# A change to a kernel

A Trainium2 kernel in raw Bass. Each change is traced through the code before it is run; then its result is given, and at the end why.

## The inputs

From the reference program:

~~~python
D_MODEL = 1024
BATCH = 1
SEQ = 512
DEPTH = 2
HEAD_DIM = 64
N_HEADS = D_MODEL // HEAD_DIM
BRANCH_WIDTH = N_HEADS * HEAD_DIM
N_MIXERS = 2
DILATED_PAIRS = ((128, 1), (512, 4), (2048, 16))
N_DIL_GROUPS = len(DILATED_PAIRS)
T5_BUCKETS = 32
T5_MAX_DISTANCE = 1024
GRID_W = 64
NA_ROWS = 8
NA_COLS = 16
NA_COL_BLOCK = 16
NA_SLAB = NA_COL_BLOCK + NA_COLS
RMS_EPS = 1e-6
NEG_INF = -1e30
N_A_LAYERS = (DEPTH + N_MIXERS - 1) // N_MIXERS
N_B_LAYERS = DEPTH // N_MIXERS
A_IN_COLS = N_DIL_GROUPS * 3 * BRANCH_WIDTH + BRANCH_WIDTH
B_IN_COLS = 4 * BRANCH_WIDTH
DEPTH_2 = 1
RWKV_HEADS = 8
RWKV_HEAD_DIM = 64
RWKV_WIDTH = RWKV_HEADS * RWKV_HEAD_DIM
DECAY_LORA = 64
ICLR_LORA = 64
GN_EPS = 64e-5
ATT_HEADS = 8
ATT_HEAD_DIM = 64
ATT_WIDTH = ATT_HEADS * ATT_HEAD_DIM
KV_LATENT = 128
IDX_HEADS = 8
IDX_HEAD_DIM = 64
TOPK_MAX = 256
Q_BLOCK = 128
NUM_BUCKETS = 32
MAX_DISTANCE = 128
NORM_EPS = 1e-6
N_SHIFT = 3 * RWKV_WIDTH + DECAY_LORA + ICLR_LORA
def setup_inputs(seed=0):
    out = dict(first_inputs(seed))
    for name, value in second_inputs(seed + 1).items():
        if name != "x":
            out[name + "_2"] = value
    return out
def setup_inputs(seed=0):
    import zlib
    import numpy as np
    out = dict(_drawn_inputs(seed))
    spreads = {}
    factors = {'norm_gain': 8.0,
     'a_q_gain': 8.0,
     'a_k_gain': 8.0,
     't5_bias': 8.0,
     'b_q_gain': 8.0,
     'b_k_gain': 8.0,
     'b_rpb': 7.016,
     'ada_b_2': 5.012,
     'norm_g_2': 4.584,
     'w2_2': 7.31,
     'a0_2': 2.811,
     'k_k_2': 49.984,
     'k_a_2': 4.95,
     'lnx_g_2': 64.0,
     'lnx_b_2': 200.0,
     'kv_norm_g_2': 24.944,
     'w_uk_2': 3.067,
     'rel_bias_2': 42.914,
     'w0_2': 3.783}
    for name, (base, spread) in spreads.items():
        noise = np.random.default_rng([zlib.crc32(name.encode()), seed]).standard_normal(out[name].shape)
        drawn = base * np.exp(spread * noise) if base else spread * noise
        out[name] = __import__('jax').numpy.asarray(drawn.astype(out[name].dtype))
    for name, factor in factors.items():
        out[name] = (out[name] * factor).astype(out[name].dtype)
    return out
~~~

## The kernel

This version passes the check below. Parts that the changes do not touch are left out, as marked.

~~~python
from contextlib import ExitStack
import numpy as np
import concourse.bass as bass
from concourse import mybir
F32 = mybir.dt.float32
F32R = mybir.dt.float32r
ALU = mybir.AluOpType
ACT = mybir.ActivationFunctionType
P = 128
SEQ = 512
D = 1024
KT = D // P
# ... lines 13 to 16 left out
MODS = 3 * KT
ADA_SLOTS = 3
# ... lines 19 to 24 stand in the diff
T5_BUCKETS = 32
REL = 256
# ... lines 27 to 35 left out
LINE = 16
NCH = SEQ // CH
LEVELS = 6
# ... lines 39 to 110 left out
    T.held = []
# ... lines 112 to 114 left out
def stage_in(nc, T, I, next_src):
    with ExitStack() as ctx:
        sb = lambda n, s: ctx.enter_context(nc.sbuf_tensor(n, s, F32))
        sem = lambda n: T.sem(n)
# ... lines 119 to 137 left out
        s_wh, s_wl = sem("si_w_high"), sem("si_w_low")
# ... lines 139 to 257 left out
def split_product(nc, out, lh, ll, rh, rl, first, last):
    nc.tensor.matmul(out, lh, rl, start=first, stop=False)
    nc.tensor.matmul(out, ll, rh, start=False, stop=False)
    return nc.tensor.matmul(out, lh, rh, start=False, stop=last)
def first_block(I, L, j):
    w_in = I[L.w_in][0].rearrange("(k p) n -> p k n", p=P)
# ... lines 264 to 267 left out
        for out, wh, wl in zip(outs, high, low):
# ... lines 269 to 272 left out
        for out, wh in zip(outs, high):
# ... lines 274 to 276 left out
def attention_layer(nc, T, I, L):
# ... lines 278 to 281 left out
    NR = NQK + (2 if L.turn_v else 1)
# ... lines 283 to 287 left out
    STEPS = PAIRS * ROWS
    VW = G * P
    name = L.name
    w_in = I[L.w_in][0].rearrange("(k p) n -> p k n", p=P)
    w_out = I[L.w_out][0].rearrange("(k p) n -> p k n", p=P)
    X, Y, HH, HL = L.x, L.y, T.HH, T.HL
# ... lines 294 to 311 left out
    T.slot0 = (slot0 + N_RING) % RING
# ... lines 313 to 331 left out
    def high(i):
        return wh[:, i] if i < RING else wvh[:, i - RING]
    def low(i):
        return wl[:, i] if i < RING else wvl[:, i - RING]
    def block_src(b):
        if b[0] == "next":
            return L.next_src(b[1])
        if b[0] == "v":
            c0 = L.w_cols(NR + b[2], b[1])
# ... lines 341 to 346 left out
    with ExitStack() as ctx:
        sb = lambda n, s: ctx.enter_context(nc.sbuf_tensor(f"{name}_{n}", s, F32))
        pb = lambda n, s: ctx.enter_context(nc.psum_tensor(f"{name}_{n}", s, F32))
        rb = lambda n, s: ctx.enter_context(nc.sbuf_tensor(f"{name}_{n}", s, F32R))
        sem = lambda n: T.sem(f"{name}_{n}")
        raw = sb("w_raw", [P, RAW, KT, P])
        wh, wl = T.wh, T.wl
# ... lines 354 to 362 left out
        bias = sb("bias", [P, BH, L.bias_cols])
# ... lines 364 to 396 left out
        s_wh, s_wl = sem("w_high"), sem("w_low")
        s_hh, s_yh = sem("h_high"), sem("y_high")
        s_yl = sem("y_low")
# ... lines 400 to 404 left out
        s_proj, s_pf = sem("projected"), sem("proj_free")
# ... lines 406 to 410 left out
        s_exp = sem("probs_ready")
        s_Ta, s_Tb, s_pa, s_pbk = sem("turned_a"), sem("turned_b"), sem("pt_a"), sem("pt_b")
        s_O, s_rc, s_pn = sem("o_ready"), sem("inv_ready"), sem("probs_normal")
        s_y = sem("y_kept")
# ... lines 415 to 436 left out
        def _(pe):
# ... lines 438 to 491 left out
            def turn(t, h):
# ... lines 493 to 503 left out
                for c in range(n):
                    bank, c0 = L.turn_at(h, c)
# ... lines 506 to 510 left out
            def apply_v(t):
# ... lines 512 to 517 left out
                bank, c0 = L.o_at(t)
# ... lines 519 to 550 left out
            slots = [slot_of(("ring", u)) for u in range(2)]
# ... lines 552 to 605 left out
        def _(act):
# ... lines 607 to 650 left out
            def exps(t, h):
# ... lines 652 to 659 left out
                nc.scalar.activation(into[:, h, 0:n], logits[:, h, 0:n], ACT.Exp, scale=-1.0,
                                     bias=col(peak, 2 * h + 1), accum_out=col(total, h)).then_inc(s_exp, 1)
# ... lines 662 to 675 left out
            def keep_pt(t, h):
# ... lines 677 to 680 left out
                bank, c0 = L.turn_at(h, 0)
# ... lines 682 to 796 left out
        def _(dve):
# ... lines 798 to 835 left out
            def soft_peak(t, h):
# ... lines 837 to 846 left out
                first, last = col(peak, 2 * h), col(peak, 2 * h + 1)
# ... lines 848 to 867 left out
            def keep_pt(t, h):
# ... lines 869 to 873 left out
                bank, c0 = L.turn_at(h, n0)
# ... lines 875 to 879 left out
            def keep_y(t):
                p, r = divmod(t, ROWS)
                bank, c0 = L.o_at(t)
# ... lines 883 to 961 left out
    L.w_in, L.w_out = "a_w_in", "a_w_out"
# ... lines 963 to 992 left out
def layer_b(T, I):
    L = Space()
    L.name, L.index, L.groups = "b", 1, 1
    L.w_in, L.w_out = "b_w_in", "b_w_out"
# ... lines 997 to 1022 left out
        v = lambda a: a.rearrange("p (c r) -> p c r", c=64, r=8)
        return o, v(psum), v(x)
# ... lines 1025 to 1036 stand in the diff
        for dst, src in self.blocks[n]:
            eng.dma_start(dst(self.tile[:, n % self.slots]), src).then_inc(self.sems[n % self.slots], 16)
    def wait(self, eng, n):
        eng.wait_ge(self.sems[n % self.slots], self.value[n])
    def at(self, n):
        return self.tile[:, n % self.slots]
def whole(w):
    return w
C_COLS = dict(pr=0, pk=512, pv=1024, wdad=1536, za=1664, q=2176, ckv=2688, zb=2816, qi=3328, ki=3840, wi=3904,
              ga=3912, gb=4936)
# ... lines 1047 to 1052 stand in the diff
W0, A0, KK, KA, RK, LG, LB, OMKA = range(8)
S_PLAN = [(kind, TILE0[kind] + j, C_COLS[kind] + j * P) for kind in ("q", "wdad", "pr", "pk", "pv")
          for j in range(1 if kind == "wdad" else 4)]
def modulated_projections(nc, T, I):
    X, HH, HL = T.X0, T.HH, T.HL
    with ExitStack() as ctx:
        sb = lambda n, s: ctx.enter_context(nc.sbuf_tensor(f"m_{n}", s, F32))
        pb = lambda n, s: ctx.enter_context(nc.psum_tensor(f"m_{n}", s, F32))
        sem = lambda n: T.sem(f"m_{n}")
        rb = lambda n, s: ctx.enter_context(nc.sbuf_tensor(f"m_{n}", s, F32R))
        wt = sb("wt", [P, 6, KT, P])
        wh, wl = T.wh, T.wl
# ... lines 1065 to 1074 left out
        ps = pb("proj", [P, 4, 512])
# ... lines 1076 to 1081 left out
        s_proj, s_take = sem("projected"), sem("taken")
        s_hh, s_wh, s_wl, s_wi = sem("h_high"), sem("w_high"), sem("w_low"), sem("wwi_split")
        s_lsq, s_lss, s_lr = sem("lat_sq"), sem("lat_ss"), sem("lat_r")
        w_in = I["w_in_2"][0].rearrange("(k p) n -> p k n", p=P)
        blocks = []
        plan = [(kind, tile) for kind, tile, _ in M_PLAN]
        for kind, _, c0 in M_PLAN:
# ... lines 1089 to 1093 left out
        ring = Ring(nc, T, "m", wt, blocks)
        NU = len(plan)
        slot0 = T.slot0
        slot = lambda u: (slot0 + u) % RING
        T.slot0 = (slot0 + NU) % RING
# ... lines 1099 to 1101 left out
        def _(sp):
            for n in range(PRE, len(blocks)):
                ring.load(sp, n)
            with nc.allow_non_contiguous_dma(reason="per-feature vectors, once"):
                sp.dma_start(latg[:, :], I["kv_norm_g_2"][0].rearrange("(d o) -> d o", o=1)).then_inc(s_latg, 16)
                sp.dma_start(wwi[:, :, :], w_in[:, :, C_COLS["wi"]:C_COLS["wi"] + 8]).then_inc(s_wwi, 16)
            sp.dma_start(T.wuk, I["w_uk_2"][0].rearrange("c h d -> c (h d)")).then_inc(T.s_kvw, 16)
            sp.dma_start(T.wuv, I["w_uv_2"][0].rearrange("c h d -> c (h d)")).then_inc(T.s_kvw, 16)
            for u in range(S_RAW):
                c0 = S_PLAN[u][2]
# ... lines 1112 to 1219 left out
def sparse_attention(nc, T, I):
    QI, KI, Q, LAT = TILE0["qi"], TILE0["ki"], TILE0["q"], TILE0["ckv"]
    AH, HP = 8, 4
    STEPS = 4 * HP
# ... lines 1224 to 1226 left out
    with ExitStack() as ctx:
        sb = lambda n, s: ctx.enter_context(nc.sbuf_tensor(f"s_{n}", s, F32))
        pb = lambda n, s: ctx.enter_context(nc.psum_tensor(f"s_{n}", s, F32))
        sem = lambda n: T.sem(f"s_{n}")
# ... lines 1231 to 1236 left out
        wh, wl = T.wh, T.wl
        now, before = sb("now", [P, 2, SEQ]), T.Y[:, 2:4, :]
# ... lines 1239 to 1252 left out
        s_S, s_l, s_exp, s_rc, s_pn, s_T, s_pt, s_O, s_y = (
            sem(n) for n in ("scores", "logits", "probs", "inv", "probs_normal", "turned", "pt", "o", "y_kept"))
        s_mu, s_onemu, s_wh, s_wl = sem("mu"), sem("one_minus_mu"), sem("w_high"), sem("w_low")
        s_wr = T.s_wr
        s_proj, s_pt_k, s_mix, s_zero = sem("projected"), sem("parts_kept"), sem("mixed"), sem("zero")
        w_in = I["w_in_2"][0].rearrange("(k p) n -> p k n", p=P)
        plan = S_PLAN
        NU = len(plan)
        slot0 = T.slot0
        slot = lambda u: (slot0 + u) % RING
        T.slot0 = (slot0 + NU) % RING
        issue = [3] * (NI - 1) + [7]
        rest, slots = NU * KT - sum(issue), 2 * STEPS + 1
# ... lines 1266 to 1277 left out
        def _(sp):
# ... lines 1279 to 1288 left out
            for u in range(RAW, NU):
                c0 = plan[u][2]
# ... lines 1291 to 1296 left out
        def _(pe):
# ... lines 1298 to 1307 left out
            stepped = 0
# ... lines 1309 to 1372 left out
        def _(act):
# ... lines 1374 to 1378 left out
            def take(u):
                kind, tile, _ = plan[u]
# ... lines 1381 to 1385 left out
                else:
# ... lines 1387 to 1393 left out
                    nc.scalar.activation(before[:, n % 2, 1:SEQ], src[:, 0:SEQ - 1], ACT.Copy,
                                         scale=col(mu, tile)).then_inc(s_pt_k, 1)
# ... lines 1396 to 1493 left out
        def _(dve):
# ... lines 1495 to 1528 left out
            def soft_peak(t, h):
                i, j = divmod(t, HP)
                w = (i + 1) * P
                if i == 0:
                    bias = table[:, 2 * j + h, 512 - w:512]
                else:
                    dve.wait_ge(s_bm, 2 * (t - HP) + h + 1)
                    bias = bm[:, h, 0:w]
# ... lines 1537 to 1541 left out
            def invert(t, h):
# ... lines 1543 to 1545 left out
                nc.vector.reciprocal(col(inv, h), col(total, h)).then_inc(s_rc, 1)
            def keep_y(t):
                i, j = divmod(t, HP)
                dve.wait_ge(s_O, t + 1)
                nc.vector.tensor_copy(T.Y[:, 4 + j, i * P:(i + 1) * P][:, ::-1], ps_o[:, t % 2, 0:P]).then_inc(s_y, 1)
# ... lines 1551 to 1571 left out
def recurrent(nc, T, I, next_src):
    NP = 4
# ... lines 1574 to 1576 left out
    STEPS = [("mt", "s"), ("m0", "v"), ("nt", "v"), ("pq", "v"), ("bt", "s"), ("kt", "s"), ("z1", "s"), ("vt", "s"),
# ... lines 1578 to 1584 left out
    BANKS = 4
# ... lines 1586 to 1589 left out
    with ExitStack() as ctx:
        sb = lambda n, s: ctx.enter_context(nc.sbuf_tensor(f"r_{n}", s, F32))
        pb = lambda n, s: ctx.enter_context(nc.psum_tensor(f"r_{n}", s, F32))
        sem = lambda n: T.sem(f"r_{n}")
# ... lines 1594 to 1596 left out
        ml = sb("ml", [P, LEVELS - 1, NCH, CH])
# ... lines 1598 to 1600 left out
        t = [sb(f"t{n}", [P, SEQ]) for n in range(6)] + [T.rn, sb("t7", [P, SEQ])]
        gn = sb("gn", [P, 2, SEQ])
# ... lines 1603 to 1615 stand in the diff
        s_take = {"v": sem("taken_v"), "s": sem("taken_s")}
        s_x0, s_xt0, s_ml = sem("x0"), sem("xt0"), sem("levels_masked")
# ... lines 1618 to 1644 left out
        def taken(p, name, half):
            i = where[name]
            e = STEPS[i][1]
            ahead = sum(HB for _, x in STEPS[:i] if x == e)
            return s_take[e], per[e] * p + ahead + half + 1
# ... lines 1650 to 1654 left out
        by_chunk = lambda x: x.rearrange("p (c n) -> p c n", n=CH)
        block = ctx.enter_context(nc.Block())
# ... lines 1657 to 1663 stand in the diff
        @block.tensor
        def _(pe):
            def prepare(p, part):
                if part == "first":
# ... lines 1668 to 1670 left out
                    for c in range(4):
                        cs = slice(c * P, (c + 1) * P)
                        mw = nc.tensor.matmul(ps_e[:, cs], wl[0:HD, p * P:(p + 1) * P], T.rw[0:HD, WA, cs], start=True,
# ... lines 1674 to 1687 left out
            def matrices(p, i, half):
# ... lines 1689 to 1692 left out
                if n >= BANKS:
                    j = n - BANKS
                    pe.wait_ge(*taken(j // (HB * NS), STEPS[j // HB % NS][0], j % HB))
# ... lines 1696 to 1706 left out
                if name[0] == "z":
                    pe.wait_ge(s_ml, MASKED * p + int(name[1]) + (2 if name[1] != "1" else 0))
                    if name[1] != "1":
                        pe.wait_ge(*taken(p, f"x{int(name[1]) - 1}", half))
                if name[0] == "x":
                    pe.wait_ge(*taken(p, "z" + name[1], half))
                    if name == "x1":
                        pe.wait_ge(s_ml, MASKED * p + 3)
                    else:
                        pe.wait_ge(*taken(p, f"y{int(name[1]) - 1}", half))
                if name[0] == "y":
                    pe.wait_ge(*taken(p, "z" + name[1], half))
                    if name[1] == str(LEVELS - 1):
                        pe.wait_ge(*taken(p, f"y{LEVELS - 2}", half))
# ... lines 1721 to 1750 left out
            def carry(p, c, phase):
# ... lines 1752 to 1754 left out
                if phase == "w":
                    if c == 0:
                        pe.wait_ge(*taken(p, "nt", 1))
                        pe.wait_ge(*taken(p, "vt", 1))
# ... lines 1759 to 1766 left out
                if phase == "u":
                    if c == 0:
                        pe.wait_ge(*taken(p, f"y{LEVELS - 1}", 1))
# ... lines 1770 to 1774 left out
                if phase == "h":
                    if c == 0:
                        pe.wait_ge(*taken(p, "kt", 1))
                        pe.wait_ge(*taken(p, "pq", 1))
# ... lines 1779 to 1800 left out
            def group_norm(p, part):
                if part == "mean":
                    pe.wait_ge(s_yk, NCH * (p + 1))
                    if p + 3 < NP:
                        pe.wait_ge(s_es, scaled(p + 3, "e_a"))
                    if p:
                        pe.wait_ge(s_gs, 4 * (p - 1) + 3)
                    nc.tensor.matmul(ps_g[:, :], T.pair_ones, T.Y[:, p, :], start=True, stop=True).then_inc(s_gn, 1)
# ... lines 1809 to 1814 stand in the diff
                for i in range(NS):
                    for half in range(HB):
                        matrices(p, i, half)
                        if p:
                            for c, phase in slot_phases[HB * i + half]:
                                carry(p - 1, c, phase)
                    for q, x in parts_at(p, i):
                        prepare(q, x)
                    for x in norms_at(p, i):
                        group_norm(p - 2, x)
            for c, phase in PHASES:
# ... lines 1826 to 1833 stand in the diff
            def level(p, n):
                g.tensor_tensor(ml[:, n - 1, :, :], mt[:, :, :], levels[:, n, :].unsqueeze(1).to_broadcast([P, NCH, CH]),
                                ALU.mult).then_inc(s_ml, 1)
            def start_inverse(p):
# ... lines 1838 to 1842 left out
                g.tensor_tensor(XT[:, p % 2, :, :], XT[:, p % 2, :, :], eye.unsqueeze(1).to_broadcast([P, NCH, CH]),
                                ALU.add).then_inc(s_ml, 1)
            def prepare(p, name):
# ... lines 1846 to 1850 left out
                if name == "ka":
# ... lines 1852 to 1854 left out
                    g.tensor_scalar(t[7][:, :], t[2][:, :], vec[:, KA, p:p + 1], vec[:, OMKA, p:p + 1], ALU.mult,
                                    ALU.add).then_inc(s_pl, 1)
# ... lines 1857 to 1859 left out
                if name == "l_after":
# ... lines 1861 to 1863 left out
                    g.tensor_tensor(by_chunk(t[4][:, :]), run[:, :, CH - 1:CH].to_broadcast([P, NCH, CH]), run,
                                    ALU.subtract).then_inc(s_pl, 1)
# ... lines 1866 to 1891 left out
            for p in range(NP):
# ... lines 1893 to 1895 left out
                for half in range(HB):
                    pool.wait_ge(*taken(p, "mt", half))
# ... lines 1898 to 1907 left out
                level(p, 4)
                nxt("l_after")
# ... lines 1910 to 1920 stand in the diff
            def prepare(p, part):
                e = lambda out, x, f, **k: nc.scalar.activation(out, x, f, **k).then_inc(s_es, 1)
                if part == "first":
# ... lines 1924 to 1926 left out
                    e(t[3][:, :], T.rw[:, PK + p, :], ACT.Copy, scale=vec[:, KK, p:p + 1])
# ... lines 1928 to 1962 left out
            def take(p, i, half):
# ... lines 1964 to 1980 left out
                nc.scalar.activation(out, src, ACT.Copy).then_inc(s_take["s"], 1)
            def keep_w(p, c):
# ... lines 1983 to 1986 left out
                nc.scalar.activation(w1[:, c % 2, :], ps_c[:, 0:CH], ACT.Copy, scale=-1.0).then_inc(s_wk, 1)
            def keep_y(p, c):
                n = NCH * p + c
                act.wait_ge(s_ym, n + 1)
                nc.scalar.activation(T.Y[:, p, chunk(c)], ps_y[:, 0:CH], ACT.Copy).then_inc(s_yk, 1)
# ... lines 1992 to 1996 left out
            def group_norm(p, part):
                if part == "mean":
                    act.wait_ge(s_gn, 2 * p + 1)
                    if p:
                        act.wait_ge(s_gp, 3 * p)
                    nc.scalar.activation(gn[:, 0, :], ps_g[:, :], ACT.Copy, scale=1.0 / HD).then_inc(s_gs, 1)
                if part == "centre":
                    act.wait_ge(s_gp, 3 * p + 1)
                    nc.scalar.activation(gn[:, 1, :], T.Y[:, p, :], ACT.Square).then_inc(s_gs, 1)
                if part == "variance":
                    act.wait_ge(s_gn, 2 * p + 2)
                    act.wait_ge(s_geps, 1)
                    nc.scalar.activation(gn[:, 0, :], ps_g[:, :], ACT.Ln, scale=1.0 / HD, bias=geps[:, 0:1]).then_inc(s_gs, 1)
                    act.wait_ge(s_gs, 4 * p + 3)
                    nc.scalar.activation(gn[:, 0, :], gn[:, 0, :], ACT.Exp, scale=-0.5).then_inc(s_gs, 1)
            for x in ("first", "sigma0", "root", "before", "whole", "after", "weighted"):
                prepare(0, x)
            for p in range(NP):
                for i in range(NS):
                    for half in range(HB):
                        take(p, i, half)
                        if p:
                            for c, phase in slot_phases[HB * i + half]:
                                carry(p - 1, c, phase)
                    for q, x in parts_at(p, i):
                        prepare(q, x)
                    for x in norms_at(p, i):
                        group_norm(p - 2, x)
            for c, phase in PHASES:
                carry(NP - 1, c, phase)
                if phase == "w" and c in (0, 1, 3):
# ... lines 2028 to 2033 stand in the diff
                v = nc.vector
                if part[:5] == "sigma":
                    n = int(part[5])
                    if n == 0:
                        dve.wait_ge(s_es, scaled(p, "e_w"))
                        v.tensor_scalar(t[0][:, :], t[0][:, :], 1.0, None, ALU.add).then_inc(s_ev, 1)
                        dve.wait_ge(s_ev, veced(p, "one_w"))
                    cs = slice(n * SEQ // SIG, (n + 1) * SEQ // SIG)
                    v.reciprocal(t[0][:, cs], t[0][:, cs]).then_inc(s_piece if n < SIG - 1 else s_ev, 1)
# ... lines 2043 to 2047 left out
                if part == "scan":
# ... lines 2049 to 2055 left out
                    v.tensor_tensor_scan(t[1][:, :], reset, t[0][:, :], 0.0, ALU.mult, ALU.add).then_inc(s_ev, 1)
# ... lines 2057 to 2059 left out
                    v.tensor_tensor(t[6][:, :], t[1][:, :], t[0][:, :], ALU.subtract).then_inc(s_ev, 1)
# ... lines 2061 to 2078 left out
            def take(p, i, half):
# ... lines 2080 to 2103 left out
                elif name[0] == "y":
                    nc.vector.tensor_tensor(XT[:, d, cs, :], src, XT[:, d, cs, :], ALU.add).then_inc(done, 1)
# ... lines 2106 to 2111 left out
            def keep_h(p, c):
# ... lines 2113 to 2118 left out
                nc.vector.scalar_tensor_tensor(out=hs[:, (c + 1) % 2, :], in0=hs[:, c % 2, :], scalar=dwc[:, p % 3, c:c + 1],
                                               in1=ps_c[:, 2 * CH:3 * CH], op0=ALU.mult, op1=ALU.add).then_inc(s_h, 1)
# ... lines 2121 to 2129 left out
            def group_norm(p, part):
                if part == "centre":
                    dve.wait_ge(s_gs, 4 * p + 1)
                    dve.wait_ge(s_yk, NCH * (p + 1))
                    nc.vector.tensor_tensor(T.Y[:, p, :], T.Y[:, p, :], gn[:, 0, :], ALU.subtract).then_inc(s_gp, 1)
                if part == "scale":
                    dve.wait_ge(s_gs, 4 * p + 4)
                    dve.wait_ge(s_gn, 2 * p + 2)
                    nc.vector.scalar_tensor_tensor(out=gn[:, 0, :], in0=T.Y[:, p, :], scalar=vec[:, LG, p:p + 1],
                                                   in1=gn[:, 0, :], op0=ALU.mult, op1=ALU.mult).then_inc(s_gp, 1)
                    dve.wait_ge(s_gp, 3 * p + 2)
                    nc.vector.scalar_tensor_tensor(out=T.Y[:, p, :], in0=gn[:, 0, :], scalar=vec[:, LB, p:p + 1],
                                                   in1=T.rw[:, PR + p, :], op0=ALU.add, op1=ALU.add).then_inc(s_gp, 1)
            for x in ("sigma0", "sigma1", "sigma2", "root", "sigma3", "scan", "kk", "b", "bm"):
                prepare(0, x)
            for p in range(NP):
                if p:
                    clear_state(p - 1)
                for i in range(NS):
                    for half in range(HB):
                        take(p, i, half)
                        if p:
                            for c, phase in slot_phases[HB * i + half]:
                                carry(p - 1, c, phase)
                    for q, x in parts_at(p, i):
                        prepare(q, x)
                    for x in norms_at(p, i):
                        group_norm(p - 2, x)
            clear_state(NP - 1)
            for c, phase in PHASES:
                carry(NP - 1, c, phase)
                if phase == "w" and c in (1, 4):
# ... lines 2162 to 2170 stand in the diff
        sem = lambda n: T.sem(f"f_{n}")
# ... lines 2172 to 2179 stand in the diff
        sig = sb("sig", [P, 2, SEQ])
        part = sb("part", [P, 2, SEQ])
        msum = sb("msum", [P, 2, SEQ])
        sq, rn = sb("sq", [P, 2, SEQ]), sb("rn", [P, LINE])
# ... lines 2184 to 2194 stand in the diff
        s_acc = sem("squares_added")
        s_norm = [sem("normal_dve"), sem("normal_act")]
# ... lines 2197 to 2199 left out
        w_in = I["w_in_2"][0].rearrange("(k p) n -> p k n", p=P)
        w_o = I["w_o_2"][0].rearrange("(k p) n -> p k n", p=P)
        pa = I["w_pa_2"][0].rearrange("(k p) n -> p k n", p=P)
        pbw = I["w_pb_2"][0].rearrange("(k p) n -> p k n", p=P)
        blocks, plan = [], []
# ... lines 2205 to 2212 stand in the diff
            for n, base in enumerate((C_COLS["ga"], C_COLS["gb"])):
                plan.append(("g", n, block_of((whole, w_in[:, :, base + m * P:base + (m + 1) * P])), range(KT), (HH, HL)))
            b = block_of((lambda w: w[:, 0:4, :], pa[:, :, cols]), (lambda w: w[:, 4:8, :], pbw[:, :, cols]))
            plan.append(("branch", 0, b, range(0, 4), (YH, YL)))
# ... lines 2217 to 2233 stand in the diff
                sp.dma_start(out[0, r * P:(r + 1) * P, :], otok[:, r, :]).then_inc(s_out, 16)
            sp.wait_ge(s_out, 64)
        @block.tensor
        def _(pe):
# ... lines 2238 to 2244 left out
            def sum_tokens(x, k, first):
                if first:
                    pe.wait_ge(s_acc, k)
                    pe.wait_ge(s_take, len(plan) - len(plan) % BANKS - BANKS + 1)
                else:
                    pe.wait_ge(s_sq, k + 1)
                for r in range(4):
                    mm = nc.tensor.matmul(ss[:, r:r + 1], x[:, r * P:(r + 1) * P], T.ones[:, 0:1], start=(first and r == 0),
                                          stop=(r == 3 and not first))
# ... lines 2254 to 2261 stand in the diff
                    pe.wait_ge(s_yl, KT)
                for k in ks:
                    if kind == "out":
                        pe.wait_ge(s_ml, k + 1)
                    mm = split_product(nc, ps[n % BANKS][:, :], high(b)[:, k, :], low(b)[:, k, :],
                                       rh[:, k, :], rl[:, k, :], k == ks[0], k == ks[-1])
                mm.then_inc(s_proj, 1)
                if kind == "out" and j:
# ... lines 2270 to 2272 left out
            sum_tokens(sq[:, (KT - 1) % 2, :], KT - 1, False)
        @block.scalar
# ... lines 2275 to 2306 stand in the diff
                    nc.scalar.activation(MH[:, m, :], msum[:, m % 2, :], ACT.Copy).then_inc(s_mh, 1)
# ... lines 2308 to 2314 stand in the diff
            square(KT - 1)
            act.wait_ge(s_ss, 1)
            nc.scalar.activation(rn[:, 0:4], ss[:, 0:4], ACT.Ln, scale=1.0 / D, bias=T.eps[:, 0:1]).then_inc(s_ln, 1)
            act.wait_ge(s_ln, 1)
            nc.scalar.activation(rn[:, 0:4], rn[:, 0:4], ACT.Exp, scale=-0.5).then_inc(s_r, 1)
            act.wait_ge(s_r, 1)
            act.wait_ge(s_tok, KT)
            for r in (1, 3):
                nc.scalar.activation(otok[:, r, :], otok[:, r, :], ACT.Copy, scale=col(rn, r)).then_inc(s_norm[1], 1)
# ... lines 2324 to 2356 stand in the diff
            def keep_token_major(k):
                dve.wait_ge(s_turn, k + 1)
                nc.vector.tensor_copy(otok[:, :, k * P:(k + 1) * P],
                                      ps_t[k % 2][:, :].rearrange("p (r n) -> p r n", r=4)).then_inc(s_tok, 1)
            for n, (kind, j, *_) in enumerate(plan):
# ... lines 2362 to 2392 stand in the diff
                    if j == 0:
                        dve.wait_ge(s_small, 16)
                        dve.wait_ge(s_y, KT)
# ... lines 2396 to 2407 left out
def build(nc, I, out):
# ... lines 2409 to 2411 left out
    with ExitStack() as ctx:
        sb = lambda n, s: ctx.enter_context(nc.sbuf_tensor(n, s, F32))
        T = Space()
        T.held = []
        def sem(name):
            T.held.append(nc.alloc_semaphore(name=name))
            return T.held[-1]
        T.sem = sem
        T.stored = nc.alloc_semaphore(name="stored")
        T.s_kvw, T.s_tab = nc.alloc_semaphore(name="kv_weights"), nc.alloc_semaphore(name="rel_table")
        T.s_scr = nc.alloc_semaphore(name="tables_stored")
        T.s_rvec = nc.alloc_semaphore(name="rwkv_vectors")
        T.s_wr = [nc.alloc_semaphore(name=f"sparse_w{i}") for i in range(S_RAW)]
        T.consts = sb("consts", [P, CONST_COLS["all"][1]])
        part = lambda n: T.consts[:, CONST_COLS[n][0]:CONST_COLS[n][0] + CONST_COLS[n][1]]
        T.ident, T.ones, T.pair_ones = part("ident"), part("ones"), part("pair_ones")
        T.X0, T.Y = sb("X0", [P, KT, SEQ]), sb("Y", [P, KT, SEQ])
        T.HH, T.HL = (ctx.enter_context(nc.sbuf_tensor(n, [P, KT, SEQ], F32R)) for n in ("h_high", "h_low"))
        ctx.enter_context(nc.sbuf_tensor("edge", [P, LINE // 2], F32, side="right"))
        rings = ctx.enter_context(ExitStack())
        ring = lambda name, slots: rings.enter_context(nc.sbuf_tensor(name, [P, slots, KT, P], F32R, side="right"))
        T.wh, T.wl = ring("w_high", RING), ring("w_low", RING)
        T.slot0 = 0
        T.pair_ones_r = ctx.enter_context(nc.sbuf_tensor("pair_ones_r", [P, P], F32R))[:, :]
        T.eps = sb("eps", [P, LINE])
        T.norm_gain = sb("norm_gain", [P, 4, KT])
        T.rn = sb("rn", [P, SEQ])
        T.mod_lines = sb("mod", [P, 2 * LINE])
        T.mod, T.wi = T.mod_lines[:, 0:MODS], sb("wi", [P, 2 * LINE])
        T.causal = part("causal")
        a, b = layer_a(T, I), layer_b(T, I)
        w_in = I["w_in_2"][0].rearrange("(k p) n -> p k n", p=P)
# ... lines 2444 to 2451 left out
        with nc.sbuf_tensor("rwkv_in", [P, C_SHIFTED, SEQ], F32) as rw, \
                nc.sbuf_tensor("rwkv_w", [P, 512], F32) as T.rwl, nc.sbuf_tensor("rwkv_vec", [P, 8, 4], F32) as T.rvec:
            T.rw = rw
            with nc.sbuf_tensor("sparse_in", [P, C_TILES - C_SHIFTED, SEQ], F32) as sp_in, \
                    nc.sbuf_tensor("sparse_table", [P, 8, 512], F32) as T.table, \
                    nc.sbuf_tensor("sparse_w_raw", [P, S_RAW, KT, P], F32) as T.wraw:
                T.wuk, T.wuv = T.Y[:, 0, :], T.Y[:, 1, :]
                T.tile = lambda t: rw[:, t, :] if t < C_SHIFTED else sp_in[:, t - C_SHIFTED, :]
                modulated_projections(nc, T, I)
                retire(nc, T)
                sparse_attention(nc, T, I)
# ... lines 2463 to 2469 stand in the diff
    import numpy as _np
# ... lines 2471 to 2474 left out
    arrays, I = {}, {}
    for name, a in {**inputs, **SHAPE_CONSTANTS}.items():
        a = _np.ascontiguousarray(a)
        arrays[f"in_{name}_dram"] = a
        I[name] = nc.dram_tensor(f"in_{name}_dram", a.shape, _mybir.dt.from_np(a.dtype), kind="ExternalInput").ap()
# ... lines 2480 to 2483 left out
~~~

## The check

Each version is built for the chip and then run in the instruction-level simulator with its race detector on. The run must end, and the outputs must be finite and agree with the reference within bounds. A version can fail by a data race, a semaphore race, a deadlock, NaN or inf, wrong values, a read of memory that it has not written, or a refusal by the build. The simulator fills memory that was never written with NaN and refuses most reads of bytes that still belong to an earlier tile.

## Change 1, to the kernel above

~~~diff
--- before.py
+++ after.py
@@ -19,6 +19,7 @@
 BH = 3
 RING = 3
 PRE = 2
+ZU = 4
 NEG = -1e30
 HUGE = 3e38
 LN_EXP_SET = "natural_log_exp_and_others"
@@ -1025,12 +1026,12 @@
     L.reorder = reorder
     return L
 class Ring:
-    def __init__(self, nc, T, name, tile, blocks):
+    def __init__(self, nc, T, name, tile, blocks, first=PRE):
         self.slots, self.tile, self.blocks = tile.shape[1], tile, blocks
         self.sems = [T.sem(f"{name}_w{i}") for i in range(self.slots)]
         count, self.value = [0] * self.slots, []
         for n, pieces in enumerate(blocks):
-            if n >= PRE:
+            if n >= first:
                 count[n % self.slots] += 16 * len(pieces)
             self.value.append(count[n % self.slots])
     def load(self, eng, n):
@@ -1047,6 +1048,7 @@
 C_SHIFTED = 13
 TILE0 = dict(pr=0, pk=4, pv=8, wdad=12, q=13, ckv=17, qi=18, ki=22)
 C_TILES = 23
+Z_ORDER = (4, 5, 6, 7, 0, 1, 2, 3)
 GN_EPS = 64e-5
 M_PLAN = [(kind, TILE0[kind] + j, C_COLS[kind] + j * P) for kind in ("ckv", "qi", "ki") for j in range(4 if kind == "qi" else 1)]
 S_RAW = 3
@@ -1603,13 +1605,13 @@
         hs, w1, uu = (sb(n, [P, 2, CH]) for n in ("hs", "w1", "uu"))
         wl, vec = T.rwl, T.rvec
         next_raw = sb("next_w_raw", [P, KT, P])
-        s_raw, s_whi, s_wlo = sem("next_w"), sem("next_w_high"), sem("next_w_low")
+        s_raw, s_whi, s_wlo, s_z = sem("next_w"), sem("next_w_high"), sem("next_w_low"), sem("z_product")
         geps = sb("geps", [P, LINE])
         masks = sb("masks", [P, CONST_COLS["all_rwkv"][1]])
         part = lambda n: masks[:, CONST_COLS[n][0]:CONST_COLS[n][0] + CONST_COLS[n][1]]
         earlier, upto, eye, reset, pairs_t = (part(n) for n in ("earlier", "upto", "eye", "reset", "pairs_turned"))
         levels = part("levels").rearrange("p (n t) -> p n t", t=CH)
-        ps_m = [pb(f"m{n}", [P, 512]) for n in range(BANKS)]
+        ps_m = T.z_banks
         ps_c, ps_y, ps_e, ps_g = pb("c", [P, 512]), pb("y", [P, 512]), pb("e", [P, 512]), pb("g", [P, 512])
         s_masks, s_geps = sem("masks"), sem("geps")
         s_m = sem("matrix")
@@ -1657,7 +1659,7 @@
         @block.sync
         def _(sp):
             sp.dma_start(masks[:, :], I["k_rwkv"]).then_inc(s_masks, 16)
-            for j in range(PRE):
+            for j in range(ZU + 1):
                 if j:
                     sp.wait_ge(s_wlo, j)
                 sp.dma_start(next_raw[:, :, :], next_src(j)).then_inc(s_raw, 16)
@@ -1809,6 +1811,21 @@
                 if part == "variance":
                     pe.wait_ge(s_gs, 4 * p + 2)
                     nc.tensor.matmul(ps_g[:, :], T.pair_ones, gn[:, 1, :], start=True, stop=True).then_inc(s_gn, 1)
+            stepped = 0
+            def z_steps(count):
+                nonlocal stepped
+                for _ in range(count):
+                    u, k = divmod(stepped, KT)
+                    if k == 0:
+                        pe.wait_ge(s_wlo, u + 1)
+                        if u == 0:
+                            for name in ("z", "y"):
+                                pe.wait_ge(*taken(NP - 1, f"{name}{LEVELS - 1}", 1))
+                    mm = split_product(nc, ps_m[u][:, :], T.wh[:, u % PRE, k, :], T.wl[:, u % PRE, k, :], T.HH[:, k, :],
+                                       T.HL[:, k, :], k == 0, k == KT - 1)
+                    if k == KT - 1:
+                        mm.then_inc(s_z, 1)
+                    stepped += 1
             prepare(0, "first")
             prepare(0, "squares")
             for p in range(NP):
@@ -1826,8 +1843,12 @@
                 carry(NP - 1, c, phase)
                 if phase == "w" and c in (0, 3):
                     group_norm(NP - 2, "variance" if c else "mean")
-            for x in ("mean", "variance"):
-                group_norm(NP - 1, x)
+                if phase in "wu":
+                    z_steps(1)
+            group_norm(NP - 1, "mean")
+            z_steps(4)
+            group_norm(NP - 1, "variance")
+            z_steps(ZU * KT - stepped)
         @block.gpsimd
         def _(pool):
             g = nc.gpsimd
@@ -1910,11 +1931,14 @@
                 level(p, 5)
                 for name in POOL[4:]:
                     nxt(name)
-            for j in range(PRE):
+            for j in range(ZU + 1):
+                i = j % PRE
                 pool.wait_ge(s_raw, 16 * (j + 1))
-                g.tensor_copy(T.wh[:, j, :, :], next_raw[:, :, :]).then_inc(s_whi, 1)
+                if j >= PRE:
+                    pool.wait_ge(s_z, j - PRE + 1)
+                g.tensor_copy(T.wh[:, i, :, :], next_raw[:, :, :]).then_inc(s_whi, 1)
                 pool.wait_ge(s_whi, j + 1)
-                g.tensor_tensor(T.wl[:, j, :, :], next_raw[:, :, :], T.wh[:, j, :, :], ALU.subtract).then_inc(s_wlo, 1)
+                g.tensor_tensor(T.wl[:, i, :, :], next_raw[:, :, :], T.wh[:, i, :, :], ALU.subtract).then_inc(s_wlo, 1)
         @block.scalar
         def _(act):
             nc.scalar.preload_act_table_set(LN_EXP_SET)
@@ -2028,6 +2052,7 @@
                     group_norm(NP - 2, {0: "mean", 1: "centre", 3: "variance"}[c])
             for x in ("mean", "centre", "variance"):
                 group_norm(NP - 1, x)
+            act.wait_ge(s_z, ZU)
         @block.vector
         def _(dve):
             def prepare(p, part):
@@ -2162,9 +2187,13 @@
                     group_norm(NP - 2, "centre" if c == 1 else "scale")
             for x in ("centre", "scale"):
                 group_norm(NP - 1, x)
+def z_column(i):
+    j = Z_ORDER[i]
+    return C_COLS["za"] + j * P if j < 4 else C_COLS["zb"] + (j - 4) * P
 def merge(nc, T, I, out):
     X, HH, HL, Y = T.X0, T.HH, T.HL, T.Y
     BANKS = 6
+    SPLIT = ZU + 1
     with ExitStack() as ctx:
         sb = lambda n, s: ctx.enter_context(nc.sbuf_tensor(f"f_{n}", s, F32))
         pb = lambda n, s: ctx.enter_context(nc.psum_tensor(f"f_{n}", s, F32))
@@ -2172,8 +2201,8 @@
         rb = lambda n, s: ctx.enter_context(nc.sbuf_tensor(f"f_{n}", s, F32R))
         wt = sb("wt", [P, 3, KT, P])
         wh3, wl3 = rb("w_high", [P, KT, P]), rb("w_low", [P, KT, P])
-        high = lambda b: wh3 if b % RING == PRE else T.wh[:, b % RING]
-        low = lambda b: wl3 if b % RING == PRE else T.wl[:, b % RING]
+        high = lambda b: wh3 if (b - ZU) % RING == PRE else T.wh[:, (b - ZU) % RING]
+        low = lambda b: wl3 if (b - ZU) % RING == PRE else T.wl[:, (b - ZU) % RING]
         YH, YL = rb("y_high", [P, KT, SEQ]), rb("y_low", [P, KT, SEQ])
         MH, ML = rb("merged_high", [P, KT, SEQ]), rb("merged_low", [P, KT, SEQ])
         e = sb("e", [P, 2, SEQ])
@@ -2184,11 +2213,11 @@
         scaled = sb("scaled", [P, 2, SEQ])
         fg = sb("fg", [P, KT])
         otok = Y[:, :, :].rearrange("p (r h) n -> p r (h n)", r=4)
-        ps = [pb(f"p{n}", [P, 512]) for n in range(BANKS)]
+        ps = T.z_banks + [pb(f"p{n}", [P, 512]) for n in range(BANKS - ZU)]
         ps_t = [pb(f"turned{n}", [P, 512]) for n in range(2)]
         ss = ps[0]
         s_small = sem("small")
-        s_proj, s_exp, s_step, s_take = sem("projected"), sem("exp"), sem("step"), sem("taken")
+        s_proj, s_exp, s_sig, s_step, s_take = sem("projected"), sem("exp"), sem("sigmoid"), sem("step"), sem("taken")
         s_y, s_m = sem("gated"), sem("merged")
         s_wh, s_wl, s_yh, s_yl, s_mh, s_ml = (
             sem(n) for n in ("w_high", "w_low", "y_high", "y_low", "merged_high", "merged_low"))
@@ -2205,8 +2234,8 @@
         def block_of(*pieces):
             blocks.append(list(pieces))
             return len(blocks) - 1
-        for j in range(8):
-            c0 = (C_COLS["za"] + j * P) if j < 4 else (C_COLS["zb"] + (j - 4) * P)
+        for n, j in enumerate(Z_ORDER):
+            c0 = z_column(n)
             plan.append(("z", j, block_of((whole, w_in[:, :, c0:c0 + P])), range(KT), (HH, HL)))
         for m in range(KT):
             cols = slice(m * P, (m + 1) * P)
@@ -2217,17 +2246,20 @@
             plan.append(("branch", 1, b, range(4, 8), (YH, YL)))
         for m in range(KT):
             plan.append(("out", m, block_of((whole, w_o[:, :, m * P:(m + 1) * P])), range(KT), (MH, ML)))
-        ring = Ring(nc, T, "f", wt, blocks)
+        ring = Ring(nc, T, "f", wt, blocks, SPLIT)
         last_use = {b: n for n, (_, _, b, _, _) in enumerate(plan)}
         gated = [n for n, u in enumerate(plan) if u[0] in "zg"]
+        def product_done(eng, n):
+            if n >= ZU:
+                eng.wait_ge(s_proj, n - ZU + 1)
         block = ctx.enter_context(nc.Block())
         @block.sync
         def _(sp):
             with nc.allow_non_contiguous_dma(reason="per-feature gains, once"):
                 sp.dma_start(fg[:, :], I["final_g_2"].rearrange("(k p) -> p k", p=P)).then_inc(s_small, 16)
-            for b in range(PRE, len(blocks)):
-                if b >= ring.slots + PRE:
-                    sp.wait_ge(s_wl, b - PRE - ring.slots + 1)
+            for b in range(SPLIT, len(blocks)):
+                if b >= ring.slots + SPLIT:
+                    sp.wait_ge(s_wl, b - SPLIT - ring.slots + 1)
                 ring.load(sp, b)
             for r in range(4):
                 sp.wait_ge(s_norm[r % 2], r // 2 + 1)
@@ -2254,8 +2286,10 @@
                 if not first:
                     mm.then_inc(s_ss, 1)
             for n, (kind, j, b, ks, (rh, rl)) in enumerate(plan):
-                if b >= PRE:
-                    pe.wait_ge(s_wl, b - PRE + 1)
+                if n < ZU:
+                    continue
+                if b >= SPLIT:
+                    pe.wait_ge(s_wl, b - SPLIT + 1)
                 if n >= BANKS:
                     pe.wait_ge(s_take, n - BANKS + 1)
                 if kind == "branch":
@@ -2275,32 +2309,35 @@
         def _(act):
             def split_high(b):
                 ring.wait(act, b)
-                if b >= RING:
-                    act.wait_ge(s_proj, last_use[b - RING] + 1)
+                if b >= ZU + RING:
+                    product_done(act, last_use[b - RING])
                 nc.scalar.activation(high(b)[:, :, :], ring.at(b), ACT.Copy).then_inc(s_wh, 1)
             def square(k):
                 act.wait_ge(s_take, len(plan) - KT + k + 1)
                 if k >= 3:
                     act.wait_ge(s_acc, k - 2)
                 nc.scalar.activation(sq[:, k % 2, :] if k else T.rn[:, :], X[:, k, :], ACT.Square).then_inc(s_sq, 1)
-            for b in range(PRE, RING):
+            for b in range(SPLIT, ZU + RING):
                 split_high(b)
             for n, (kind, j, b, *_) in enumerate(plan):
                 if kind in "zg":
                     i = gated.index(n)
-                    act.wait_ge(s_proj, n + 1)
+                    ei = e[:, i % 2, :]
+                    product_done(act, n)
                     if i >= 2:
-                        if i - 2 < 8:
-                            act.wait_ge(s_step, 2 * (i - 1))
-                        else:
-                            act.wait_ge(s_take, gated[i - 2] + 1)
-                    nc.scalar.activation(e[:, i % 2, :], ps[n % BANKS][:, :], ACT.Exp, scale=-1.0).then_inc(s_exp, 1)
-                if kind == "z" and j:
-                    act.wait_ge(s_y, j)
-                    nc.scalar.activation(YH[:, j - 1, :], Y[:, j - 1, :], ACT.Copy).then_inc(s_yh, 1)
+                        act.wait_ge(s_take, gated[i - 2] + 1)
+                    nc.scalar.activation(ei, ps[n % BANKS][:, :], ACT.Exp, scale=-1.0).then_inc(s_exp, 1)
+                    if kind == "z":
+                        act.wait_ge(s_exp, i + 1)
+                        nc.scalar.activation(ei, ei, ACT.Ln, bias=T.ones[:, 0:1]).then_inc(s_sig, 1)
+                        act.wait_ge(s_sig, 2 * i + 1)
+                        nc.scalar.activation(ei, ei, ACT.Exp, scale=-1.0).then_inc(s_sig, 1)
+                if kind == "z" and n:
+                    act.wait_ge(s_y, n)
+                    nc.scalar.activation(YH[:, Z_ORDER[n - 1], :], Y[:, Z_ORDER[n - 1], :], ACT.Copy).then_inc(s_yh, 1)
                 if kind == "g" and n == 8:
                     act.wait_ge(s_y, KT)
-                    nc.scalar.activation(YH[:, KT - 1, :], Y[:, KT - 1, :], ACT.Copy).then_inc(s_yh, 1)
+                    nc.scalar.activation(YH[:, Z_ORDER[-1], :], Y[:, Z_ORDER[-1], :], ACT.Copy).then_inc(s_yh, 1)
                 if kind == "g" and j == 0 and n > 8:
                     m = (n - 8) // 4 - 1
                     act.wait_ge(s_m, m + 1)
@@ -2308,7 +2345,7 @@
                 if kind == "out" and j == 0:
                     act.wait_ge(s_m, KT)
                     nc.scalar.activation(MH[:, KT - 1, :], msum[:, (KT - 1) % 2, :], ACT.Copy).then_inc(s_mh, 1)
-                if last_use[b] == n and b + RING < len(blocks):
+                if last_use[b] == n and ZU <= b < len(blocks) - RING:
                     split_high(b + RING)
                 if kind == "out" and j:
                     square(j - 1)
@@ -2324,33 +2361,34 @@
         @block.gpsimd
         def _(pool):
             def split_low(b):
-                pool.wait_ge(s_wh, b - PRE + 1)
+                pool.wait_ge(s_wh, b - SPLIT + 1)
                 nc.gpsimd.tensor_tensor(low(b)[:, :, :], ring.at(b), high(b)[:, :, :],
                                         ALU.subtract).then_inc(s_wl, 1)
             def merged_low(m):
                 pool.wait_ge(s_mh, m + 1)
                 nc.gpsimd.tensor_tensor(ML[:, m, :], msum[:, m % 2, :], MH[:, m, :], ALU.subtract).then_inc(s_ml, 1)
-            for b in range(PRE, RING):
+            for b in range(SPLIT, ZU + RING):
                 split_low(b)
             for n, (kind, j, b, *_) in enumerate(plan):
-                if kind == "z" and j:
-                    pool.wait_ge(s_yh, j)
-                    nc.gpsimd.tensor_tensor(YL[:, j - 1, :], Y[:, j - 1, :], YH[:, j - 1, :], ALU.subtract).then_inc(s_yl, 1)
+                if kind == "z" and n:
+                    i = Z_ORDER[n - 1]
+                    pool.wait_ge(s_yh, n)
+                    nc.gpsimd.tensor_tensor(YL[:, i, :], Y[:, i, :], YH[:, i, :], ALU.subtract).then_inc(s_yl, 1)
                 if kind == "g" and n == 8:
                     pool.wait_ge(s_yh, KT)
-                    nc.gpsimd.tensor_tensor(YL[:, KT - 1, :], Y[:, KT - 1, :], YH[:, KT - 1, :],
-                                            ALU.subtract).then_inc(s_yl, 1)
+                    i = Z_ORDER[-1]
+                    nc.gpsimd.tensor_tensor(YL[:, i, :], Y[:, i, :], YH[:, i, :], ALU.subtract).then_inc(s_yl, 1)
                 if kind == "g" and j == 0 and n > 8:
                     merged_low((n - 8) // 4 - 1)
                 if kind == "branch" and j == 1:
                     m = (n - 8) // 4
-                    if last_use[b] == n and b + RING < len(blocks):
+                    if last_use[b] == n and ZU <= b < len(blocks) - RING:
                         split_low(b + RING)
                     pool.wait_ge(s_take, 8 + 4 * m + 4)
                     nc.gpsimd.tensor_tensor(msum[:, m % 2, :], part[:, 0, :], part[:, 1, :], ALU.add).then_inc(s_m, 1)
                     if m == KT - 1:
                         merged_low(m)
-                elif last_use[b] == n and b + RING < len(blocks):
+                elif last_use[b] == n and ZU <= b < len(blocks) - RING:
                     split_low(b + RING)
         @block.vector
         def _(dve):
@@ -2362,31 +2400,30 @@
                 src = ps[n % BANKS][:, :]
                 if kind in "zg":
                     i = gated.index(n)
-                    dve.wait_ge(s_exp, i + 1)
                     ei = e[:, i % 2, :]
-                    nc.vector.tensor_scalar(ei, ei, 1.0, None, ALU.add).then_inc(s_step, 1)
-                    dve.wait_ge(s_step, 2 * i + 1 if i < 8 else 8 + i + 1)
                     if kind == "z":
+                        dve.wait_ge(s_sig, 2 * i + 2)
                         if i:
                             dve.wait_ge(s_y, i)
-                        nc.vector.reciprocal(sig[:, 0, :], ei).then_inc(s_step, 1)
-                        dve.wait_ge(s_step, 2 * i + 2)
-                        nc.vector.tensor_tensor(sig[:, 1, :], sig[:, 0, :], src, ALU.mult).then_inc(s_take, 1)
+                        nc.vector.tensor_tensor(sig[:, 1, :], ei, src, ALU.mult).then_inc(s_take, 1)
                         dve.wait_ge(s_take, n + 1)
                         nc.vector.tensor_tensor(Y[:, j, :], Y[:, j, :], sig[:, 1, :], ALU.mult).then_inc(s_y, 1)
                     else:
+                        dve.wait_ge(s_exp, i + 1)
+                        nc.vector.tensor_scalar(ei, ei, 1.0, None, ALU.add).then_inc(s_step, 1)
+                        dve.wait_ge(s_step, i - KT + 1)
                         dve.wait_ge(s_y, KT)
                         dve.wait_ge(s_take, n)
                         nc.vector.reciprocal(sig[:, j, :], ei).then_inc(s_take, 1)
                 elif kind == "branch":
                     m = (n - 8) // 4
-                    dve.wait_ge(s_proj, n + 1)
+                    product_done(dve, n)
                     dve.wait_ge(s_take, n - 1)
                     if m:
                         dve.wait_ge(s_m, m)
                     nc.vector.tensor_tensor(part[:, j, :], src, sig[:, j, :], ALU.mult).then_inc(s_take, 1)
                 else:
-                    dve.wait_ge(s_proj, n + 1)
+                    product_done(dve, n)
                     nc.vector.scalar_tensor_tensor(out=X[:, j, :], in0=src, scalar=T.mod[:, 2 * KT + j:2 * KT + j + 1],
                                                    in1=X[:, j, :], op0=ALU.mult, op1=ALU.add).then_inc(s_take, 1)
                     dve.wait_ge(s_take, n + 1)
@@ -2463,7 +2500,8 @@
                 retire(nc, T)
             rings.close()
             T.wh, T.wl = ring("merge_w_high", PRE), ring("merge_w_low", PRE)
-            recurrent(nc, T, I, lambda j: w_in[:, :, C_COLS["za"] + j * P:C_COLS["za"] + (j + 1) * P])
+            T.z_banks = [ctx.enter_context(nc.psum_tensor(f"z{n}", [P, 512], F32)) for n in range(ZU)]
+            recurrent(nc, T, I, lambda j: w_in[:, :, z_column(j):z_column(j) + P])
             retire(nc, T)
         merge(nc, T, I, out)
 def kernel(**inputs):
~~~

### Trace

1. Hunks, in order.
 - `ZU = 4`; `Ring` takes `first`; `Z_ORDER = (4,5,6,7,0,1,2,3)`.
 - `recurrent`: new `s_z`; `ps_m = T.z_banks`; the sync loop and the pool split loop run 5 blocks instead of 2, slots `j % PRE`; PE gets `z_steps` between carries; ACT ends with `act.wait_ge(s_z, ZU)`.
 - `merge`: `SPLIT = 5`; `high`/`low` rotate by `b - ZU`; `ps = T.z_banks + 2 banks`; new `s_sig`; z order; `s_proj` counts start at unit 4 through `product_done`; the z sigmoid becomes Exp, Ln, Exp on ACT; `s_step` counts only g units.
 - `build`: four PSUM tensors `z0..z3`; `next_src` uses `z_column`.

2. PSUM space. `recurrent` holds z0..z3 plus `c`, `y`, `e`, `g`: 8 banks of 2 KiB. `merge` holds z0..z3, p0, p1, `turned0`, `turned1`: 8 banks. The Trainium skill's PSUM page gives 8 banks per partition, so both are full and neither overflows. The tensors enter the build's `ctx`, so they outlive `recurrent`. SBUF does not grow.

3. Are the matrix banks free when PE writes z products? The tail starts after every `matrices(3, i, half)`. `z_steps` first waits `taken(3, "z5", 1)` and `taken(3, "y5", 1)`. Half-step n waits for n-4, so only the last four half-steps can be unread. The end of STEPS is left out, but y5 waits for z5 and y4, and z5 waits for x4. Whether the tail is y4, z5, y5 or z5, y4, y5, the waits cover it: y4 was already waited for by PE before y5. Half 0 comes before half 1 in one in-order engine's count. The banks are clear under either order.

4. Accumulation. In `z_steps`, k == 0 gives `start=first` on the first of 24 matmuls, and k == 7 stops. Carry and group-norm matmuls come in between, but they write `ps_c`, `ps_y`, `ps_g`. `first_mm` clears only the bank it writes, so the open z group keeps its bits.

5. Step count. With `LEVELS = 6` and masks of CH columns, a chunk of 64 gives NCH = 8 (the line for CH is left out). Phases w and u would give 16 steps, then 4, then `ZU * KT - stepped` = 12, total 32. The last call takes up any remainder while the earlier ones stay at or below 32. u runs 0..3 inside `ps_m`.

6. Weight slots in `recurrent`. Pool j=0,1 fill slots 0,1. j=2 waits `s_z >= 1`, when u=0, the reader of slot 0, is complete; j=3 waits 2; j=4 waits 3, when u=2 has left slot 0. PE u waits `s_wlo >= u+1`, and the low split follows `s_whi >= j+1`, so high is landed too. `next_raw`: sync waits `s_wlo >= j` before load j, so both reads of load j-1 are finished, and pool waits `s_raw >= 16(j+1)` with only one DMA in flight. The count cannot be filled by another transfer.

7. Can this cycle? PE at stepped 16 (u=2) waits `s_wlo 3`; pool j=2 needs `s_raw 48` and `s_z 1`; `s_z 1` was issued at stepped 7; load 2 needs `s_wlo 2`, which needs no `s_z`. For u=3: pool j=3 needs `s_z 2`, issued at stepped 15. Pool reaches its split loop after its p=3 work, whose printed waits concern main-loop takes of matrices that PE issued earlier. The y5 take on DVE comes before DVE's tail carries. No edge returns to PE.

8. Contents. `next_src(j)` is `z_column(j)`: j=0..3 give zb columns 0..3, j=4 gives za 0. In the merge plan n=0..3 are j=4..7 and n=4 is j=0, using the same function. `Y[:, 4..7]` is the sparse output, gated by zb; `Y[:, 0..3]` goes with za. The pairing is unchanged.

9. Handover. Block 4 lies in slot 0; `high(4)` has (4-4)%3 = 0, so `T.wh[:, 0]`. Block 5 goes to slot 1, read last by u=3, and ACT waited `s_z >= 4` before leaving the block. That wait also precedes ACT's Exp of banks 0..3. The final `s_wlo` increment (5) has no printed waiter; the pool write of `T.wl[:, 0]` is read by merge PE at n=4 across the end of `nc.Block()` and `retire`. Their bodies are not printed; stage boundaries such as this carry every buffer of the program, so the forecast rests on the block end joining the engines.

10. Merge ring. `Ring(..., SPLIT)` counts from block 5. Sync b=8 waits `s_wl >= 1` (block 5 split, same raw slot 2); b=39 waits 32, block 36. `split_high(5)`, `(6)` up front; block 4 at n=4 triggers 7 with `product_done(4)`: `s_proj >= 1`, the first counted product. `split_low(b)` waits `s_wh >= b-4`, PE waits `s_wl >= b-4`. The last trigger is b=36, which gives 39. All 40 blocks are covered, none twice.

11. Banks in merge. n=4,5 use p0,p1 with no wait; their bytes belonged to the previous stage. n=6 waits `s_take >= 1`: DVE has read bank 0 after ACT's Exp. n=47 waits 42. `ss = ps[0]` waits `s_take >= 43`, unit 42, the last on bank 0.

12. Removed waits. The old e-buffer wait used `s_step`; it becomes `s_take >= gated[i-2]+1`. For i=2 that is 1: DVE's multiply, the last read of `e[:, 0]`, increments it. For i=8 it is 7, unit 6. For i=10, gated[8]=8, value 9, the reciprocal. The old `s_exp` wait on DVE for z is replaced by `s_sig >= 2i+2`, incremented only by ACT: i=0 gives 1, 2; i=7 gives 15, 16. ACT waits `s_exp >= i+1` and `s_sig >= 2i+1` between its own in-place steps, as same-engine read-after-write needs.

13. DVE for g: `s_step >= i-7`, i=8 gives 1, i=23 gives 16, one increment each. `sig[:, 0]` is no longer written by z; `sig[:, 1]` is protected by `s_y >= i`, and for g by `s_y >= KT`.

14. Does DVE still see the z product? `src` is read after `s_sig`, which follows ACT's `product_done(n)`; for n<4 it follows ACT's `s_z` wait. ACT's PSUM read finished before `s_exp`, so both readers of one bank are ordered.

15. Numbers. exp(-ln(1+exp(-z))) is the sigmoid. Could Ln make NaN? Its argument is at least 1. `T.ones[:, 0:1]` is a [P,1] fp32 bias that merge's PE also reads. Exp and Ln share one set.

16. Y splitting. At n=1 ACT waits `s_y >= 1`, copies Y[:, 4]; pool waits `s_yh >= 1` and uses the same index. At n=8 index 3 is done. All eight are covered, and branch waits `s_yl >= KT`. ACT at n=8 issues Exp before waiting `s_y 8`; DVE needs only `s_sig 16` for that. No loop arises.

17. Weighing. No count, bank or slot comes out wrong. The riskiest new access is PE writing z products into `ps_m` while the inverse is being read, closed by `pe.wait_ge(*taken(NP - 1, f"{name}{LEVELS - 1}", 1))`; next is reading z banks across stages, closed by `act.wait_ge(s_z, ZU)`. What remains unseen includes the end of STEPS and the block end. The version is expected to pass.

Verdict before the run: it passes the check (chance of passing: 85 in 100).

### Result

The version passed the check. It also gave the right result on a Trainium2 chip.

## Why change 1 passed

A near version deadlocked:

~~~text
DeadlockException: Deadlock detected!
simulate(): machine quiescent with 52 timeline(s) still parked — deadlock:
  core 0 I-17711: parked on SemWait { wait: SyncWait { sync_type: semaphore, id: 117, ant_name: Some("f_w_low"), wait_mode: sem_ge_imm, wait_value: Some(1), wait_reg: None }, receive_overhead_ns: 0 }
  core 0 I-17818: parked on SemWait { wait: SyncWait { sync_type: semaphore, id: 117, ant_name: Some("f_w_low"), wait_mode: sem_ge_imm, wait_value: Some(1), wait_reg: None }, receive_overhead_ns: 29 }
~~~

From that version to this one:

~~~diff
--- before.py
+++ after.py
@@ -2362,5 +2362,5 @@
         def _(pool):
             def split_low(b):
-                pool.wait_ge(s_wh, b - PRE + 1)
+                pool.wait_ge(s_wh, b - SPLIT + 1)
                 nc.gpsimd.tensor_tensor(low(b)[:, :, :], ring.at(b), high(b)[:, :, :],
                                         ALU.subtract).then_inc(s_wl, 1)
~~~

Merge now starts its own weight splits at block 5, so every count of splits must start there. `s_wh` is raised once per `split_high`, first for b=5. `pool.wait_ge(s_wh, b - SPLIT + 1)` asks 1 for block 5, 2 for block 6 and 35 for block 39, always the matching increment.

The near version kept `b - PRE + 1`, so `split_low(5)` asked for 4. ACT raises 2 up front (blocks 5 and 6) and a third for block 7, once product 4 gives `s_proj` 1; product 4 needs no `s_wl`, since `b >= SPLIT` is false for block 4. ACT's next step, `product_done(act, 5)`, needs `s_proj` 2. PE's unit 5 waits `s_wl >= 1`, which only `split_low(5)` gives. Pool waits for 4 with 3 present: a cycle on every schedule.

The message shows two instructions parked on `f_w_low` at 1. Likely they are PE at unit 5 and sync's load of block 8, since `b - SPLIT - ring.slots + 1` is 8 - 5 - 3 + 1 = 1. The message names no engines.

The rule comes from the code: where a semaphore is raised once per item, in order, a wait for an item's own increment must be offset by the first index that the semaphore counts.

The z products stay ordered by `pe.wait_ge(s_wlo, u + 1)`, `pool.wait_ge(s_z, j - PRE + 1)` and `act.wait_ge(s_z, ZU)`; versions without these are not run.

The trace in hindsight. Step 10 decided it: it set `split_low(b)`'s wait at `s_wh >= b-4` beside the first split, block 5, and checked the sync and PE counts on the same base. Its numbers recount: 40 blocks, 48 units, last trigger 36.

Step 16 has one false phrase, "DVE needs only `s_sig 16`": at n=7 it also waits `s_y` 7 and `s_take` 8, both raised by DVE itself, so no loop follows.

Steps 3, 4, 5 and 7 lean on left-out STEPS, carry, CH and Pool lines; step 9 on the unprinted `retire` and block end. The simulator and chip runs found no failure from those doubts here; they do not prove each ordering.

To carry over. When a stage hands some of its work to the stage before it, recompute the base of every wait that counts the remaining items, on each engine, at the first item and at the first item that depends on a product.
